# A change to a kernel

A Trainium2 kernel in raw Bass. Each change is traced through the code before it is run; then its result is given, and at the end why.

## The inputs

From the reference program:

~~~python
D_MODEL = 1024
BATCH = 1
SEQ = 2048
DEPTH = 2
CHUNK = 64
N_META = 16
Q_BLOCK = 128
N_MIXERS = 2
MLA_HEADS = 16
QK_NOPE = 64
QK_ROPE = 32
V_HEAD = 64
Q_LORA = 384
KV_LORA = 256
MLA_WIDTH = MLA_HEADS * V_HEAD
MLA_IN = Q_LORA + KV_LORA + QK_ROPE + MLA_WIDTH
ROPE_BASE = 10000.0
CONV_WIDTH = D_MODEL
CONV_K = 3
CONV_IN = 4 * CONV_WIDTH
DN_ALPHA = (2 * DEPTH) ** 0.25
DN_BETA = (8 * DEPTH) ** -0.25
N_MLA_LAYERS = (DEPTH + 1) // 2
N_CONV_LAYERS = DEPTH // 2
LN_EPS = 1e-5
RMS_EPS = 1e-6
NEG_INF = -1e30
kernel_name = 'chunked_mla_shortconv_deepnorm_trunk'
_drawn_inputs = setup_inputs
def setup_inputs(seed: int = 0) -> dict:
    key = jax.random.key(seed)
    ks = jax.random.split(key, 20)
    f32 = jnp.float32
    nrm = lambda k, shape, s: jax.random.normal(k, shape, f32) * s
    x = nrm(ks[0], (BATCH, SEQ, D_MODEL), 1.0)
    offset = jax.random.randint(ks[1], (BATCH, 1), 0, 8, dtype=jnp.int32) * CHUNK
    positions = (offset + jnp.arange(SEQ, dtype=jnp.int32)[None, :]).astype(jnp.int32)
    meta_tokens = nrm(ks[2], (N_META, D_MODEL), 1.0)
    ln_g = 1.0 + nrm(ks[3], (DEPTH, D_MODEL), 0.02)
    ln_b = nrm(ks[4], (DEPTH, D_MODEL), 0.02)
    mla_w_in = nrm(ks[5], (N_MLA_LAYERS, D_MODEL, MLA_IN), D_MODEL ** -0.5)
    mla_q_norm_g = 1.0 + nrm(ks[6], (N_MLA_LAYERS, Q_LORA), 0.02)
    mla_w_uq = nrm(ks[7], (N_MLA_LAYERS, Q_LORA, MLA_HEADS * (QK_NOPE + QK_ROPE)), Q_LORA ** -0.5)
    mla_kv_norm_g = 1.0 + nrm(ks[8], (N_MLA_LAYERS, KV_LORA), 0.02)
    mla_w_uk = nrm(ks[9], (N_MLA_LAYERS, KV_LORA, MLA_HEADS * QK_NOPE), KV_LORA ** -0.5)
    mla_w_uv = nrm(ks[10], (N_MLA_LAYERS, KV_LORA, MLA_HEADS * V_HEAD), KV_LORA ** -0.5 * DN_BETA)
    mla_w_o = nrm(ks[11], (N_MLA_LAYERS, MLA_WIDTH, D_MODEL), MLA_WIDTH ** -0.5 * DN_BETA)
    conv_w_in = nrm(ks[12], (N_CONV_LAYERS, D_MODEL, CONV_IN), D_MODEL ** -0.5)
    conv_w = nrm(ks[13], (N_CONV_LAYERS, CONV_K, CONV_WIDTH), CONV_K ** -0.5)
    conv_w_out = nrm(ks[14], (N_CONV_LAYERS, CONV_WIDTH, D_MODEL), CONV_WIDTH ** -0.5 * DN_BETA)
    return {'x': x, 'positions': positions, 'meta_tokens': meta_tokens,
            'ln_g': ln_g, 'ln_b': ln_b,
            'mla_w_in': mla_w_in, 'mla_q_norm_g': mla_q_norm_g, 'mla_w_uq': mla_w_uq,
            'mla_kv_norm_g': mla_kv_norm_g, 'mla_w_uk': mla_w_uk, 'mla_w_uv': mla_w_uv,
            'mla_w_o': mla_w_o,
            'conv_w_in': conv_w_in, 'conv_w': conv_w, 'conv_w_out': conv_w_out}
def setup_inputs(seed=0):
    import zlib
    import numpy as np
    out = dict(_drawn_inputs(seed))
    spreads = {}
    factors = {'meta_tokens': 8.0,
     'mla_w_in': 5.577,
     'mla_q_norm_g': 8.0,
     'mla_w_uq': 6.371,
     'mla_kv_norm_g': 8.0,
     'mla_w_uk': 6.791,
     'mla_w_uv': 5.574,
     'mla_w_o': 5.581}
    for name, (base, spread) in spreads.items():
        noise = np.random.default_rng([zlib.crc32(name.encode()), seed]).standard_normal(out[name].shape)
        drawn = base * np.exp(spread * noise) if base else spread * noise
        out[name] = __import__('jax').numpy.asarray(drawn.astype(out[name].dtype))
    for name, factor in factors.items():
        out[name] = (out[name] * factor).astype(out[name].dtype)
    return out
~~~

## The kernel

This version passes the check below. Parts that the changes do not touch are left out, as marked.

~~~python
import concourse.bass as bass
import numpy as np
from concourse import mybir
from collections import namedtuple
from contextlib import ExitStack
F32 = mybir.dt.float32
F32R = mybir.dt.float32r
I32 = mybir.dt.int32
ALU = mybir.AluOpType
ACT = mybir.ActivationFunctionType
AX = mybir.AxisListType.X
P = 128
D = 1024
KD = D // P
SEQ, META = 2048, 16
# ... lines 16 to 18 left out
HEADS, NOPE, ROPE, VH = 16, 64, 32, 64
PAIRS = HEADS // 2
QL, KVL = 384, 256
KQ, KKV = QL // P, KVL // P
# ... lines 23 to 27 left out
HALF = 512
NT = SEQ // P
# ... lines 30 to 43 left out
CA = 258
NCA = T // CA
# ... lines 46 to 52 left out
    tiles = [(0, META)] + [(META + P * b, P) for b in range(SEQ // P)]
    return [(t0, n) for t0, n in tiles if c * CA < t0 + n <= c * CA + CA]
def outputs_of(kind, g):
# ... lines 56 to 59 left out
    keys = [("k", m, None, "ACT" if m % 2 else "DVE") for m in range(PAIRS)]
    return keys + [("v", b, half, "ACT") for b in range(len(value_tiles(g))) for half in range(2)]
OUTS = [(kind, g) + o for kind, g in STEPS_P if kind != "p" for o in outputs_of(kind, g)]
# ... lines 63 to 65 left out
STAGE = 8
def stage_slots():
    slot, stores, after, at = [], [0] * STAGE, [], 0
    last, queries_stored = [None] * STAGE, []
    for o in OUTS:
        n = 2 if o[2] in "vr" else 1
        at = (at + n - 1) // n * n % STAGE
# ... lines 73 to 81 left out
        at = (at + n) % STAGE
    return slot, after, [16 * n for n in stores], queries_stored
SLOT, SLOT_AFTER, STORED, QUERIES_STORED = stage_slots()
W_BIG = [("x", m) for m in range(3)] + [("uk", k) for k in range(KKV)] + [("uv", k) for k in range(KKV)] + \
        [("x", m) for m in range(3, 8)]
PIECES = [(name, n, i % 2 * 2, 2) for i, (name, n) in enumerate(W_BIG)] + \
# ... lines 88 to 92 left out
    last, loads, free, value = [-1] * 4, [0] * 4, [], []
    for i, (_, _, q, n) in enumerate(PIECES):
# ... lines 95 to 111 left out
def load_queries(sp, raw, h, queries, semaphore, parts=range(3)):
    qn_d, qc_d, qs_d = queries
    at = 32 * (h % 4)
    of = qn_d[h // 2, 64 * (h % 2):64 * (h % 2) + 64, :], qc_d[h // 4, at:at + 32, :], qs_d[h // 4, at:at + 32, :]
    for n in parts:
        sp.dma_start(raw[(0, 64, 96)[n]:(64, 96, P)[n], :], of[n]).then_inc(semaphore, 16)
def load_values(sp, raw_v, h, v_d, semaphore, parts=range(3)):
    cols = slice(h * VH, h * VH + VH)
    blocks = raw_v.rearrange("p (b d) -> p b d", d=VH)
# ... lines 121 to 126 left out
def stage_p(nc, own, dram):
# ... lines 128 to 130 left out
    stored = own.stored
    with ExitStack() as ctx:
        sb = lambda n, s, d=F32: ctx.enter_context(nc.sbuf_tensor(n, s, d))
        sem = lambda n: ctx.enter_context(nc.semaphore(n))
# ... lines 135 to 137 left out
        banks = ctx.enter_context(nc.psum_tensor("p_banks", [P, 8, HALF], F32))
# ... lines 139 to 146 left out
        first_in, first_hi, first_split = (sem("p_first_" + n) for n in ("in", "hi", "split"))
# ... lines 148 to 168 left out
        def piece_to(i, lo):
            name, n, _, _ = PIECES[i]
# ... lines 171 to 175 left out
        def stage_of(r, rows=P):
            return stage[0:rows, SLOT[r] * CA:SLOT[r] * CA + (HALF if OUTS[r][2] == "v" else CA)]
        def bank_of(r, rows=P):
# ... lines 179 to 189 left out
        def _(sp):
            def load_piece(i):
                if PIECE_FREE[i]:
                    sp.wait_ge(w_split, PIECE_FREE[i])
                name, n, q, _ = PIECES[i]
# ... lines 195 to 201 left out
            def store(r):
                kind, g, what, m, half, _ = OUTS[r]
                sp.wait_ge(taken[TAKER[r]], TAKEN[r])
                if what == "v":
                    t0, rows = value_tiles(g)[m]
# ... lines 207 to 270 left out
        def _(pool):
# ... lines 272 to 283 left out
        def _(act):
# ... lines 285 to 315 left out
            def take(r):
                rows = rows_of(r)
# ... lines 318 to 322 left out
            def split_half_x0(n):
                act.wait_ge(x0_in[n], 16)
                nc.scalar.activation(x_hi[:, 0, 4 * n:4 * n + 4], x_raw[:, 4 * n:4 * n + 4, :], ACT.Copy).then_inc(xh_done, 1)
            def first_keys():
                act.wait_ge(first_in, FIRST_KEYS)
                act.wait_ge(made, OUTS_OF["o", LAST_P][-1] + 1)
                nc.scalar.activation(k_hi[:, 0, :], rot[:, :], ACT.Copy).then_inc(first_hi, 1)
                nc.scalar.activation(k_hi[64:P, 1, :], rot[64:P, :], ACT.Copy).then_inc(first_hi, 1)
            def first_queries():
                act.wait_ge(first_in, FIRST_KEYS + 48)
                nc.scalar.activation(q_hi[:, 0, :], rot[:, :], ACT.Copy).then_inc(first_hi, 1)
# ... lines 334 to 340 left out
            for kind, g in STEPS_P:
                if kind == "p":
                    if g == 0:
                        continue
                    if g == 1:
# ... lines 346 to 350 left out
                        for half in range(2):
                            for part in range(2):
                                nc.scalar.activation(rot[64 * part:64 * part + 32, half * HALF_T:half * HALF_T + HALF_T],
                                                     ang[64 * half + 32 * part:64 * half + 32 * part + 32, :], ACT.Sin).then_inc(sined, 1)
# ... lines 355 to 361 left out
                else:
# ... lines 363 to 366 left out
                    keys = g < NCA
# ... lines 368 to 390 left out
        def _(pe):
# ... lines 392 to 422 left out
            def make(r):
                kind, g, what, m, half, _ = OUTS[r]
                rows = rows_of(r)
# ... lines 426 to 433 left out
                elif what == "v":
                    t0, _ = value_tiles(g)[m]
# ... lines 436 to 472 left out
        def _(dve):
# ... lines 474 to 492 left out
            def keep_key():
                dve.wait_ge(proj, 3)
                dve.wait_ge(angle_step, 1)
                nc.vector.tensor_copy(kt, banks[:, 2, 0:CA]).then_inc(k_turned, 1)
# ... lines 497 to 511 left out
            def mean_taken(g):
                dve.wait_ge(mean, g + 1)
                nc.vector.tensor_scalar(ms, banks[:, 3, 0:CA], RMS_EPS, None, ALU.add).then_inc(ms_done, 1)
# ... lines 515 to 520 left out
            def normalise(g):
                n, first = tiles_of(g), 0 if g < NCA else KKV
# ... lines 523 to 528 left out
            def take(r):
                dve.wait_ge(made, r + 1)
                for s, n in SLOT_AFTER[r]:
                    dve.wait_ge(stored[s], n)
# ... lines 533 to 539 left out
            def split_half_x0(n):
                dve.wait_ge(xh_done, n + 1)
                part = slice(4 * n, 4 * n + 4)
                ins = nc.vector.tensor_tensor(x_lo[:, 0, part], x_raw[:, part, :], x_hi[:, 0, part].bitcast(F32), ALU.subtract)
                ins.then_inc(x_split, 1)
            def first_keys():
                dve.wait_ge(first_hi, 2)
                nc.vector.tensor_tensor(k_lo[:, 0, :], rot[:, :], k_hi[:, 0, :].bitcast(F32), ALU.subtract).then_inc(first_split, 1)
                nc.vector.tensor_tensor(k_lo[64:P, 1, :], rot[64:P, :], k_hi[64:P, 1, :].bitcast(F32), ALU.subtract).then_inc(first_split, 1)
            def first_queries():
                dve.wait_ge(first_hi, 3)
                nc.vector.tensor_tensor(q_lo[:, 0, :], rot[:, :], q_hi[:, 0, :].bitcast(F32), ALU.subtract).then_inc(first_split, 1)
# ... lines 552 to 560 left out
            for kind, g in STEPS_P:
# ... lines 562 to 602 left out
                if g >= NCA:
# ... lines 604 to 619 left out
                    continue
                first = 1
                for r in mine[0:first]:
# ... lines 623 to 625 left out
                for r in mine[first:first + 1]:
# ... lines 627 to 629 left out
                for r in mine[first + 1:first + 2]:
                    take(r)
                split_weights(extra[0:2])
                for r in mine[first + 2:first + 3]:
# ... lines 634 to 637 left out
                for r in mine[first + 3:first + 4]:
# ... lines 639 to 641 left out
                for r in mine[first + 4:]:
                    take(r)
PSLOTS = 14
Own = namedtuple("Own", "region big_hi big_lo rot work small w_raw x_raw stage means gains rope small_b raw_v o_b o_t p ident stored o_out r_out gate_out meta meta_in")
GROUND_P = 2 * P + KKV + KQ + 3
def own_memory(nc, ctx, outer, ident, ground, big_hi, big_lo):
    sb = lambda n, s, d=F32: ctx.enter_context(nc.sbuf_tensor(n, s, d))
    sem = lambda n: outer.enter_context(nc.semaphore(n))
    region = sb("region", [P, 8 * T], F32R)
    sizes = [T, 2 * KQ * CA, 6 * CA, 4 * HALF, KD * CA, STAGE * CA]
    arena = ground[:, 0:sum(sizes)]
    rot, work, small, w_raw, x_raw, stage = (arena[:, sum(sizes[:n]):sum(sizes[:n + 1])] for n in range(6))
    raw_v = work[:, 0:(NT + 1) * VH]
    o_b, o_t = (arena[:, at:at + 2 * P + META] for at in (T + (NT + 1) * VH, T + (NT + 1) * VH + 2 * P + META))
    p = arena[:, sum(sizes) - PSLOTS * HALF:].rearrange("p (a b) -> p a b", b=HALF)
    means, g_sb, rc = (ground[:, sum(sizes) + at:sum(sizes) + to] for at, to in ((0, 2 * P), (2 * P, 2 * P + KKV + KQ), (2 * P + KKV + KQ, GROUND_P)))
    return Own(region, big_hi, big_lo, rot, work, small, w_raw, x_raw, stage, means.rearrange("p (a c) -> p a c", c=P), g_sb, rc, ground[:, sum(sizes):], raw_v, o_b, o_t, p, ident,
               [sem(f"stored{i}") for i in range(STAGE)],
               [sem(f"o_out{i}") for i in range(2)], sem("r_out"), sem("gate_out"), work[:, 2 * P:2 * P + (KD + 3) * META].rearrange("p (a t) -> p a t", t=META), sem("meta_in"))
# ... lines 661 to 663 left out
UNIT_CHUNKS = [(2,), (2, 2), (3, 3), (2, 3, 3), (3, 3, 4), (3, 3, 3, 3), (3, 3, 4, 4), (3, 3, 3, 3, 4)]
UNITS = len(UNIT_CHUNKS)
RING, MAXCH = 5, 5
META_TILE = NT
# ... lines 668 to 679 left out
LAG = {"T": 9, "P": 6, "H": 6, "C": 1, "L": 10, "A": 2}
def blocks_of(u, x):
    b0 = sum(UNIT_CHUNKS[u][:x])
    return ([(0, META, 0)] if x == 0 else []) + [(META + P * b, P, b + 1) for b in range(b0, b0 + UNIT_CHUNKS[u][x])]
def tile_blocks(u, j, x):
    if j == META_TILE:
# ... lines 686 to 691 stand in the diff
    return (0, META) if j == META_TILE else (META + P * j, P)
def tile_columns(u, j):
    first = 2 * P if j == META_TILE else P * (j % 2)
    return slice(first, first + tile_tokens(j)[1])
def chunk_count(u, j):
    return 1 if j == META_TILE else len(UNIT_CHUNKS[u])
SCORES = [(h, u, j, x) for h in range(HEADS) for u in range(UNITS) for j in unit_tiles(u) for x in range(chunk_count(u, j))]
SCORE_AT = {s: n for n, s in enumerate(SCORES)}
PRODUCTS = [(h, u, x) for h in range(HEADS) for u in range(UNITS) for x in range(len(UNIT_CHUNKS[u]))]
# ... lines 701 to 706 stand in the diff
PRODUCTS_PER_HEAD = len(PRODUCTS) // HEADS
def same_parity(n):
    return n // 2 + 1 + (n // UNITS + 1 if n % 2 == 0 else 0)
def steps(order):
    count = {}
    lagging = [n < LAG.get(letter, 0) for i, letter in enumerate(order) for n in [order[:i].count(letter)]]
    first = [letter for letter, late in zip(order, lagging) if not late]
    last = [letter for letter, late in zip(order, lagging) if late]
    out = []
    for letter in first + list(order) * (HEADS - 1) + last:
# ... lines 717 to 725 left out
FIRST_STAGED = (PSLOTS * HALF - STAGE * CA) // HALF
def stage_b(nc, own, dram):
    k_d, v_d, queries, z_d, w_o, o_d, r_d, g_d = dram
    ident, wo_hi, wo_lo, raw, raw_v, p, o_b, o_t = own.ident, own.big_hi, own.big_lo, own.rot, own.raw_v, own.p, own.o_b, own.o_t
    stored = own.stored
    k_hi, k_lo, q_hi, q_lo = first_parts(own)
    raw_w = own.work[:, 0:D]
    with ExitStack() as ctx:
        sb = lambda n, s, d=F32: ctx.enter_context(nc.sbuf_tensor(n, s, d))
        sem = lambda n: ctx.enter_context(nc.semaphore(n))
        v = sb("b_v", [P, 2, NT + 1, 2 * VH], F32R)
        pt_hi, pt_lo = sb("b_pt_hi", [P, 2, 8 * P], F32R), sb("b_pt_lo", [P, 2, 8 * P], F32R)
        sizes = [2 * MAXCH, 8, 2 * (NT + 1) * MAXCH, 2 * (NT + 1), 1]
        cmax, nmax, csum, r_sb, zero = (own.small_b[:, sum(sizes[:i]):sum(sizes[:i + 1])] for i in range(5))
        cmax, r_sb = (a.rearrange("p (a b) -> p a b", a=2) for a in (cmax, r_sb))
        csum = csum.rearrange("p (a b c) -> p a b c", a=2, c=MAXCH)
        banks = ctx.enter_context(nc.psum_tensor("b_ring", [P, RING, HALF], F32))
        tb = ctx.enter_context(nc.psum_tensor("b_transposed", [P, 2, 4, P], F32))
        ob = ctx.enter_context(nc.psum_tensor("b_o_ps", [P, HALF], F32))
# ... lines 745 to 750 stand in the diff
        scores, m_done, exps = sem("b_scores"), sem("b_m_done"), sem("b_exps")
        t_done, pt_hi_done, pt_split, pv_done = sem("b_t_done"), sem("b_pt_hi_done"), sem("b_pt_split"), sem("b_pv_done")
        o_copied, o_done, o_out = sem("b_o_copied"), sem("b_o_done"), own.o_out
        r_done, r_out, dve_step = sem("b_r_done"), own.r_out, sem("b_dve_step")
        r_turned, r_copied = sem("b_r_turned"), sem("b_r_copied")
        r_t = own.work[0:NT + 1, 0:P]
        gate_in, weighted, gated, sums_set = (sem("b_" + n) for n in ("gate_in", "weighted", "gated", "sums_set"))
        gate_out = own.gate_out
        block = ctx.enter_context(nc.Block())
        raw_v_blocks = raw_v.rearrange("p (b d) -> p b d", d=VH)
        half = lambda n: slice(64 * (n % 2), 64 * (n % 2) + 64)
        unit_width = lambda n: 2 * P + META if n % UNITS == 0 else 2 * P
# ... lines 763 to 768 stand in the diff
        def _(sp):
            def next_keys(h):
                if h:
                    sp.wait_ge(q_split, h)
                if h >= 3:
                    sp.wait_ge(gate_out, 16 * (2 * h - 4))
                sp.dma_start(raw[0:64, :], k_d[(h + 1) // 2, 64 * ((h + 1) % 2):64 * ((h + 1) % 2) + 64, :]).then_inc(raw_in, 16)
            def next_queries(h, parts):
                sp.wait_ge(k_split, h + 1)
# ... lines 778 to 784 stand in the diff
                    sp.wait_ge(v_split, h)
                load_values(sp, raw_v, h + 1, v_d, raw_v_in, parts)
            def next_weights(h):
                sp.wait_ge(v_split, h + 1)
                sp.dma_start(raw_w, w_o[h]).then_inc(raw_v_in, 16)
            def output(n):
                h, u = n // UNITS, n % UNITS
                sp.wait_ge(o_done, n + 1)
                rows = o_d[h // 2, 64 * (h % 2):64 * (h % 2) + 64, :]
                t0 = META + 2 * P * u
                sp.dma_start(rows[:, t0:t0 + 2 * P], o_t[half(n), 0:2 * P]).then_inc(o_out[n % 2], 16)
                if u == 0:
                    sp.dma_start(rows[:, 0:META], o_t[half(n), 2 * P:]).then_inc(o_out[n % 2], 16)
            def sums(h):
                sp.wait_ge(r_done, h + 1)
                sp.dma_start(r_d[h:h + 1, META:T].rearrange("a (j p) -> p (a j)", p=P), r_sb[:, h % 2, 0:NT], allow_slow_non_contiguous=True).then_inc(r_out, 16)
                sp.dma_start(r_d[h:h + 1, 0:META].rearrange("a p -> p a"), r_sb[0:META, h % 2, NT:], allow_slow_non_contiguous=True).then_inc(r_out, 16)
            def last_sums():
                sp.wait_ge(r_copied, 1)
                sp.dma_start(r_d[HEADS - 1:HEADS, META:T].rearrange("a (j p) -> (a j) p", p=P), r_t[0:NT, :]).then_inc(r_out, 16)
                sp.dma_start(r_d[HEADS - 1:HEADS, 0:META], r_t[NT:NT + 1, 0:META]).then_inc(r_out, 16)
            def meta_tile():
                sp.wait_ge(gate_out, 16 * (2 * HEADS - 4))
                sp.dma_start(own.meta[:, 0:KD - 1], g_d[0:KD - 1, :, 0:META].rearrange("k p t -> p k t")).then_inc(own.meta_in, 16)
                sp.dma_start(own.meta[:, META_GATE], z_d[KD - 1, :, 0:META]).then_inc(own.meta_in, 16)
                for n in range(2):
                    sp.wait_ge(o_out[0], 16 * same_parity((HEADS - 1 - n) * UNITS))
                sp.dma_start(own.meta[:, META_LAST], o_d[KD - 1, :, 0:META]).then_inc(own.meta_in, 16)
            def meta_sums():
                sp.wait_ge(r_out, 32 * HEADS)
                for e in range(2):
                    sp.dma_start(own.meta[64 * e:64 * e + 64, META_SUMS], r_d[HEADS - 2 + e:HEADS - 1 + e, 0:META].to_broadcast([64, META])).then_inc(own.meta_in, 16)
            def ungated(m):
                pair = m // 4
                if m == 0:
                    for s in range(STAGE):
                        sp.wait_ge(stored[s], STORED[s])
                if m % 4 == 0:
                    sp.wait_ge(r_out, 32 * (2 * pair + 2))
                    sp.wait_ge(o_out[0], 16 * same_parity((2 * pair + 2) * UNITS - 2))
                    sp.wait_ge(o_out[1], 16 * same_parity((2 * pair + 2) * UNITS - 1))
                if m:
                    sp.wait_ge(gate_out, 16 * m)
                sp.wait_ge(q_split, min(m // 2 + 3, HEADS - 1))
                sp.dma_start(raw_gate[:, 0], o_d[pair, :, gate_cols(m)]).then_inc(gate_in, 16)
                sp.dma_start(raw_gate[:, 1], z_d[pair, :, gate_cols(m)]).then_inc(gate_in, 16)
                for e in range(2):
                    sp.dma_start(raw_gate[64 * e:64 * e + 64, 2], r_d[2 * pair + e:2 * pair + e + 1, gate_cols(m)].to_broadcast([64, GATE])).then_inc(gate_in, 16)
# ... lines 833 to 835 left out
            for h in range(HEADS):
                for u in range(UNITS):
                    if u == 0 and h + 1 < HEADS:
                        next_keys(h)
                    if u == 2 and h + 1 < HEADS:
                        next_queries(h, (0,))
                    if u == 3 and h + 1 < HEADS:
                        next_queries(h, (1, 2))
                        next_values(h, (0, 1))
                    if u == 4 and h + 1 < HEADS:
# ... lines 846 to 856 left out
                    if h == HEADS - 1 and u == UNITS - 1:
# ... lines 858 to 860 left out
                    output(h * UNITS + u)
# ... lines 862 to 864 left out
        def _(pool):
            nc.gpsimd.memset(zero[:, :], 0.0).then_inc(zero_set, 1)
            pool.wait_ge(zero_set, 1)
            nc.gpsimd.memset(csum[:, :, 0:META_TILE, :], 0.0).then_inc(sums_set, 1)
            nc.gpsimd.memset(csum[:, :, META_TILE, :], 0.25).then_inc(sums_set, 1)
# ... lines 870 to 874 left out
            none = zero[:, 0:1].to_broadcast([P, 2 * VH])
            for par in range(2):
                nc.gpsimd.tensor_tensor(v[:, par, 0, :], none, none, ALU.add).then_inc(sums_set, 1)
# ... lines 878 to 883 left out
            def split_keys(h):
# ... lines 885 to 887 left out
                hi_then(round_hi(nc, k_hi[0:64, h % 2, :], raw[0:64, :], zero[0:64, :]))
                nc.gpsimd.tensor_tensor(k_lo[0:64, h % 2, :], raw[0:64, :], k_hi[0:64, h % 2, :].bitcast(F32), ALU.subtract).then_inc(k_split, 1)
                pool.wait_ge(k_split, h)
            def split_queries(h):
                pool.wait_ge(raw_in, queries_loaded(h))
                hi_then(round_hi(nc, q_hi[:, h % 2, :], raw[:, :], zero))
                nc.gpsimd.tensor_tensor(q_lo[:, h % 2, :], raw[:, :], q_hi[:, h % 2, :].bitcast(F32), ALU.subtract).then_inc(q_split, 1)
                pool.wait_ge(q_split, h)
            def split_values(h):
                pool.wait_ge(raw_v_in, 48 * h + 16 * min(h - 1, WO_PIECES))
                if h >= 2:
                    pool.wait_ge(pv_done, PRODUCTS_PER_HEAD * (h - 1))
# ... lines 900 to 905 stand in the diff
                pool.wait_ge(raw_v_in, 48 * (k + 1) + 16 * (k + 1))
# ... lines 907 to 913 stand in the diff
                    split_queries(h + 1)
                    split_values(h + 1)
                if h >= 2:
                    gate(2 * h - 4)
                if h < WO_PIECES:
# ... lines 919 to 922 left out
        def _(act):
            act.wait_ge(sums_set, 4)
            nc.scalar.activation(v[:, 0, 1:, 0:VH], raw_v_blocks[:, 1:], ACT.Copy).then_inc(first_hi, 1)
            nc.scalar.activation(v[0:META, 0, 0, 0:VH], raw_v_blocks[0:META, 0], ACT.Copy).then_inc(first_hi, 1)
            for letter, n in SCALAR_STEPS:
                if letter == "E":
                    h, u, j, x = SCORES[n]
                    rows, w = tile_tokens(j)[1], sum(b[1] for b in tile_blocks(u, j, x))
                    tile = TILE_NUMBER[h, u, j]
                    if x == 0:
                        act.wait_ge(m_done, tile + 1)
                    if n == FIRST_STAGED:
                        for s in range(STAGE):
# ... lines 936 to 942 stand in the diff
                    if n == LAST_SUMS_AT:
                        act.wait_ge(r_turned, 1)
# ... lines 945 to 955 stand in the diff
                    nc.scalar.activation(o_b[half(n), 0:w], ob[64:P, 0:w], ACT.Copy).then_inc(o_copied, 1)
        @block.tensor
        def _(pe):
            pe.wait_ge(tb_set, 1)
            for letter, n in TENSOR_STEPS:
                if letter == "S":
                    h, u, j, x = SCORES[n]
                    if n and n % PER_HEAD == 0:
                        pe.wait_ge(q_split, h)
                    if n >= RING:
                        pe.wait_ge(exps, n - RING + 1)
                    t0, rows = tile_tokens(j)
                    blocks = tile_blocks(u, j, x)
                    k0, w = blocks[0][0], sum(b[1] for b in blocks)
                    split_matmul(nc, banks[0:rows, n % RING, 0:w], q_hi[:, h % 2, t0:t0 + rows], q_lo[:, h % 2, t0:t0 + rows],
                                 k_hi[:, h % 2, k0:k0 + w], k_lo[:, h % 2, k0:k0 + w], True, True).then_inc(scores, 1)
                elif letter == "T":
                    if n == LAST_SUMS_AT:
# ... lines 974 to 1009 stand in the diff
            steps = [0]
            def then(ins):
                steps[0] += 1
                ins.then_inc(dve_step, 1)
                dve.wait_ge(dve_step, steps[0])
            nc.vector.memset(tb[:, :, :, :], 0.0).then_inc(tb_set, 1)
# ... lines 1016 to 1021 stand in the diff
                    dve.wait_ge(r_out, 32 * (h - 1))
# ... lines 1023 to 1028 stand in the diff
                    if n % PER_HEAD == RING + 3 and h:
                        inverse_sums(h - 1)
                    rows, w, chunks = tile_tokens(j)[1], sum(b[1] for b in tile_blocks(u, j, x)), chunk_count(u, j)
                    tile, bank = TILE_NUMBER[h, u, j], banks[:, n % RING]
                    dve.wait_ge(scores, n + 1)
                    if x == chunks - 1 and j != META_TILE:
                        then(nc.vector.memset(bank[0:64, w - 64:w], MASKED))
                    top = nmax[0:rows, tile % 8:tile % 8 + 1] if chunks == 1 else cmax[0:rows, tile % 2, x:x + 1]
                    ins = nc.vector.tensor_reduce(top, bank[0:rows, 0:w], AX, ALU.max, negate=(chunks == 1))
                    if chunks == 1:
                        ins.then_inc(m_done, 1)
                    elif x == chunks - 1:
                        then(ins)
# ... lines 1042 to 1053 stand in the diff
                    w = unit_width(n)
                    dve.wait_ge(o_copied, n + 1)
                    if n >= 2:
                        dve.wait_ge(o_out[n % 2], 16 * same_parity(n - 2))
                    nc.vector.tensor_tensor(o_t[half(n), 0:w], ob[0:64, 0:w], o_b[half(n), 0:w], ALU.add).then_inc(o_done, 1)
NTC = TP // P
def half_stats(nc, y, stats, half):
    nc.vector.bn_stats(stats[:, 6 * half:6 * half + 6], y[:, half * HALF:half * HALF + HALF])
def row_variance(nc, dve, then, y, stats, var_done):
    dve.drain()
    then(nc.vector.bn_aggr(stats[:, 12:14], stats[:, 0:12]))
    nc.vector.tensor_scalar(stats[:, 14:15], stats[:, 13:14], LN_EPS, None, ALU.add).then_inc(var_done, 1)
def inverse_deviation(nc, dve, then, stats, rooted, root_count):
# ... lines 1067 to 1070 left out
    then(nc.vector.tensor_scalar(stats[:, 17:18], stats[:, 17:18], -0.5, 1.5, ALU.mult, ALU.add))
    then(nc.vector.tensor_tensor(stats[:, 16:17], stats[:, 16:17], stats[:, 17:18], ALU.mult))
def normalise_rows(nc, then, y, stats, gb, affined):
    then(nc.vector.scalar_tensor_tensor(y, y, stats[:, 12:13], gb[0], ALU.subtract, ALU.mult))
    nc.vector.scalar_tensor_tensor(y, y, stats[:, 16:17], gb[1], ALU.mult, ALU.add).then_inc(affined, 1)
# ... lines 1076 to 1078 left out
WD = 344
# ... lines 1080 to 1088 left out
MADE_AT = {nm: i + 1 for i, nm in enumerate(DORDER)}
FIRST_USE = [m for n, m in DORDER if n == 0]
FIRST_AT = {0: 7, 1: 4, 4: 3}
SECOND_AT = {j + 2: m for j, m in enumerate(FIRST_USE)}
next_of = lambda n: n + 1 if n and n + 1 < NPAIRS else None
WORDER = [(0, m) for m in FIRST_USE[:4]]
for i, (n, m) in enumerate(DORDER):
    in_order = ((0, FIRST_AT.get(i)), (1, SECOND_AT.get(i)), (next_of(n), m))
    WORDER += [(k, part) for k, part in in_order if k is not None and part is not None]
SUM_PART_AT = {1: 5, 5: 6, 6: 7, 7: 3}
rows_step = lambda p, j: MADE_AT[PER_PASS * p - 1, 1] + 2 * j
ROWS_AT = {rows_step(p, j): (p, m) for p in range(1, PASSES) for j, m in enumerate(FIRST_USE)}
W_AT = {nm: i + 1 for i, nm in enumerate(WORDER)}
W_SUM = {5: 0, 6: 1, 7: 2, 3: 3}
H_SUM = {5: 0, 6: 1, 7: 2, 4: 3}
GROUND = max(T + 2 * KQ * CA + 6 * CA + 4 * HALF + KD * CA + STAGE * CA + GROUND_P, KD * 2 * WD + 3 * KH * WD + 4 * KH * P)
# ... lines 1105 to 1123 left out
def stage_cde(nc, ident, ground, big, o_out, r_out, gate_out, meta, meta_in, dram):
    x_rows, og_d, o_d, z_d, r_d, ln, h_d, h_t_d, w_conv, taps_d, s_d, g_d, w_out, ln_e, out = dram
    wo_hi, wo_lo = (big[:, n * KD * D:(n + 1) * KD * D].rearrange("p (k c) -> p k c", c=D) for n in range(2))
    with ExitStack() as ctx:
        sb = lambda n, s, d=F32: ctx.enter_context(nc.sbuf_tensor(n, s, d))
        sem = lambda n: ctx.enter_context(nc.semaphore(n))
        part = lambda a, at, n: a[:, at:at + n]
        rows_first = sb("d_rows_first", [P, 4 * KH * WD], F32R)
        gt, g_tiles = sb("c_gt", [P, 4 * KD * P], F32R), sb("c_g", [P, 3 * KD * P], F32R)
        small, tiles = sb("c_small", [P, 9 * P]), sb("c_tiles", [P, 6 * D])
# ... lines 1134 to 1138 left out
        rows, y = ([part(tiles, (2 * i + n) * D, D) for i in range(3)] for n in range(2))
# ... lines 1140 to 1154 left out
        banks = ctx.enter_context(nc.psum_tensor("cd_banks", [P, 8, HALF], F32))
# ... lines 1156 to 1164 left out
        bank = lambda n, m: banks[:, BANK[m][n % 2], 0:WD]
# ... lines 1166 to 1193 left out
        first, second = slice(0, WD), slice(WD, 2 * WD)
# ... lines 1195 to 1207 left out
        def load_sums(queue, i):
            t0, n = tokens(i)
            for e in range(2):
                queue.dma_start(r_in[64 * e:64 * e + 64, i % 3, 0:n], r_d[HEADS - 2 + e:HEADS - 1 + e, t0:t0 + n].to_broadcast([64, n])).then_inc(g_loaded[i % 3], 16)
        @block.sync
        def _(sp):
            def load(i):
                t0, n = tokens(i)
                if i == 1:
                    sp.wait_ge(gate_out, 16 * (2 * HEADS - 4))
# ... lines 1218 to 1221 left out
                if i == 2:
                    sp.wait_ge(r_out, 32 * HEADS)
                if i >= 2:
                    load_sums(sp, i)
                if i == 1:
                    sp.wait_ge(o_out[0], 16 * same_parity(HEADS * UNITS - 2))
                    sp.wait_ge(o_out[1], 16 * same_parity(HEADS * UNITS - 3))
                if i == NTC - 2:
                    sp.wait_ge(o_out[1], 16 * same_parity(HEADS * UNITS - 1))
                sp.dma_start(last_in[:, i % 3, 0:n], o_d[KD - 1, :, t0:t0 + n]).then_inc(g_loaded[i % 3], 16)
            def load_rows(i):
# ... lines 1233 to 1235 left out
                sp.dma_start(rows[i % 3][0:n], x_rows[t0:t0 + n, :]).then_inc(rows_in[i % 3], 16)
# ... lines 1237 to 1265 left out
            sp.dma_start(gb_ln, ln.to_broadcast([P, 2, D])).then_inc(ln_in, 16)
# ... lines 1267 to 1340 left out
            sp.dma_start(e_gb, ln_e.to_broadcast([P, 2, D])).then_inc(e_ln_in, 16)
# ... lines 1342 to 1348 left out
            for half in range(2):
                cols = slice(half * HALF, half * HALF + HALF)
                sp.wait_ge(e_last_affined, half + 1)
                sp.dma_start(out[SEQ - P:SEQ, cols], e_y[:, 1, cols]).then_inc(e_rows_out[1], 16)
# ... lines 1353 to 1355 left out
        def _(act):
            def gate_hi(i):
# ... lines 1358 to 1361 left out
                nc.scalar.activation(gt_hi[:, i % 2, 0:KD - 1, 0:n], gated_raw(i)[:, :, 0:n], ACT.Copy).then_inc(gt_hi_done, 1)
                act.wait_ge(gated, i + 1)
                nc.scalar.activation(gt_hi[:, i % 2, KD - 1, 0:n], last_raw(i)[:, 0:n], ACT.Copy).then_inc(gt_hi_done, 1)
# ... lines 1365 to 1368 left out
            def turn(i):
# ... lines 1370 to 1372 left out
                for half in range(2):
                    act.wait_ge(th_done, 2 * i + half + 1)
                    nc.scalar.activation(ht[:, i % 2, 4 * half:4 * half + 4, 0:n],
                                         h_ps(i, half).rearrange("p (k t) -> p k t", t=P)[:, :, 0:n], ACT.Copy).then_inc(ht_done, 1)
                act.wait_ge(ht_done, 2 * i + 2)
                act.dma_start(h_t_d[:, :, at_row(i):at_row(i) + n].rearrange("k p t -> p k t"), ht[:, i % 2, :, 0:n]).then_inc(ht_out[i % 2], 16)
            def weights_hi(n, m):
# ... lines 1380 to 1387 left out
                nc.scalar.activation(w_hi[m], w_of(n, m), ACT.Copy).then_inc(w_hi_done, 1)
            def rows_hi(p, m):
# ... lines 1390 to 1401 left out
                nc.scalar.activation(h_hi[m], h_of(m), ACT.Copy).then_inc(h_hi_done, 1)
            def copy(n, m):
# ... lines 1404 to 1409 left out
                nc.scalar.activation(u[:, i], bank(n, m), ACT.Copy).then_inc(u_copied, 1)
# ... lines 1411 to 1495 left out
        def _(pe):
            def project(i):
                n = tokens(i)[1]
                pe.wait_ge(gt_split, 2 * i + 2)
                for half in range(2):
                    if i >= 2:
                        pe.wait_ge(y_done, 2 * (i - 2) + half + 1)
                    cols = slice(half * HALF, half * HALF + HALF)
# ... lines 1504 to 1507 left out
            def project_last(i):
                pe.wait_ge(gt_split, 2 * i + 2)
                pe.wait_ge(y_done, 2 * (i - 2) + 2)
                for k in range(KD):
                    for half in range(2):
                        cols = slice(half * HALF, half * HALF + HALF)
# ... lines 1514 to 1536 left out
            for n, m in DORDER:
# ... lines 1538 to 1557 left out
                for k in range(KH):
                    cols = slice(k * P, k * P + P)
# ... lines 1560 to 1580 left out
        def _(dve):
# ... lines 1582 to 1598 left out
            def residual(i):
# ... lines 1600 to 1604 left out
                for half in range(2):
                    cols = slice(half * HALF, half * HALF + HALF)
# ... lines 1607 to 1698 left out
            def later_norm(i, par, last=False):
# ... lines 1700 to 1707 left out
                for half in range(2):
                    cols = slice(half * HALF, half * HALF + HALF)
# ... lines 1710 to 1715 left out
                if last:
                    for half in range(2):
                        cols = slice(half * HALF, half * HALF + HALF)
# ... lines 1719 to 1811 left out
    for at in (0, 64):
# ... lines 1813 to 1835 left out
def program(nc, ins, out):
# ... lines 1837 to 1842 left out
    with ExitStack() as ctx:
        ident = ctx.enter_context(nc.sbuf_tensor("identity", [P, P], F32))
# ... lines 1845 to 1864 left out
~~~

## The check

Each version is built for the chip and then run in the instruction-level simulator with its race detector on. The run must end, and the outputs must be finite and agree with the reference within bounds. A version can fail by a data race, a semaphore race, a deadlock, NaN or inf, wrong values, a read of memory that it has not written, or a refusal by the build. The simulator fills memory that was never written with NaN and refuses most reads of bytes that still belong to an earlier tile. The race detector takes semaphore waits and drains, with what follows from them, as order. Queue order serves between TensorE's matmuls and transposes, except in the row-tile case below; on another engine it does not order a compute instruction's write after an earlier compute instruction's read, whatever the distance. It also counts as data races, when nothing orders them, two engines on one PSUM bank and 32-partition quadrant, reads included; two matmuls from different row tiles of one tiling mode into one bank and quadrant; and two Pool instructions in which different Q7 cores both read or both write the same 16 partitions, the cores being counted from each operand's start partition. A wait on an engine's compute instruction covers its earlier compute instructions. Most reads of SBUF or PSUM bytes last written under another tensor's name are refused, padding included.

## Change 1, to the kernel above

~~~diff
--- before.py
+++ after.py
@@ -686,6 +686,9 @@
         return blocks_of(u, 0)[:1]
     blocks = blocks_of(u, x)
     return blocks[:-1] if j % 2 == 0 and x == len(UNIT_CHUNKS[u]) - 1 else blocks
+def turned_blocks(u, j, x):
+    blocks = tile_blocks(u, j, x)
+    return blocks[1:] if x == 0 and j != META_TILE and j % 2 == 0 else blocks
 def unit_tiles(u):
     return ([META_TILE] if u == 0 else []) + [2 * u, 2 * u + 1]
 def tile_tokens(j):
@@ -701,6 +704,12 @@
 TURNED = [(SCORE_AT[h, u, j, x], g) for g, (h, u, x) in enumerate(PRODUCTS) for j in unit_tiles(u) if x < chunk_count(u, j)]
 TURNED_AT = {n: k for k, (n, _) in enumerate(TURNED)}
 LAST_TURNED = [max(k for k, (_, gg) in enumerate(TURNED) if gg == g) for g in range(len(PRODUCTS))]
+META_COPIED = 32
+COPIES = [(SCORE_AT[h, u, 2 * u, 0], SCORE_AT[h, u, 2 * u + 1, 0]) for h in range(HEADS) for u in range(UNITS)]
+COPIES_AT = {max(TURNED_AT[odd] - 3, 0): n for n, (even, odd) in enumerate(COPIES)}
+COPY_OF = {even: n for n, (even, odd) in enumerate(COPIES)}
+def tile_first(j, x):
+    return META_COPIED if x == 0 and j != META_TILE and j % 2 else 0
 UNIT_ENDS = [g for g, (h, u, x) in enumerate(PRODUCTS) if x == len(UNIT_CHUNKS[u]) - 1]
 TILE_NUMBER = {t: n for n, t in enumerate((h, u, j) for h in range(HEADS) for u in range(UNITS) for j in unit_tiles(u))}
 PER_HEAD = len(SCORES) // HEADS
@@ -745,6 +754,7 @@
         raw_in, raw_v_in = sem("b_raw_in"), sem("b_raw_v_in")
         zero_set, tb_set = sem("b_zero_set"), sem("b_tb_set")
         first_hi, first_split, hi_done = sem("b_first_hi"), sem("b_first_split"), sem("b_hi_done")
+        v_repeated, meta_copied = sem("b_v_repeated"), sem("b_meta_copied")
         keys_loaded = lambda h: 64 * (h - 1) + 16
         queries_loaded = lambda h: 64 * h
         k_split, q_split, v_split, wo_split = sem("b_k_split"), sem("b_q_split"), sem("b_v_split"), sem("b_wo_split")
@@ -763,6 +773,9 @@
         def turned(pt, g, u, blocks):
             w = unit_width(u)
             return pt[:, g % 2, 0:blocks * w].rearrange("p (c q) -> p c q", q=w)
+        def turned_tile(pt, g, u, j, x):
+            first = len(tile_blocks(u, j, x)) - len(turned_blocks(u, j, x))
+            return turned(pt, g, u, len(tile_blocks(u, j, x)))[:, first:, tile_columns(u, j)]
         raw_gate = raw[:, :].rearrange("p (a t) -> p a t", t=GATE)
         gate_cols = lambda m: slice(m % 4 * GATE, m % 4 * GATE + GATE)
         @block.sync
@@ -778,7 +791,7 @@
                 load_queries(sp, raw, h + 1, queries, raw_in, parts)
             def next_values(h, parts):
                 if h == 0:
-                    sp.wait_ge(first_split, 2)
+                    sp.wait_ge(first_split, 3)
                 elif h <= WO_PIECES:
                     sp.wait_ge(wo_split, h)
                 else:
@@ -900,6 +913,8 @@
                 hi_then(nc.gpsimd.tensor_tensor(v[0:META, h % 2, 0, 0:VH], raw_v_blocks[0:META, 0], zero[0:META, 0:1].to_broadcast([META, VH]), ALU.add))
                 hi_then(round_hi(nc, v[:, h % 2, 1:, 0:VH], raw_v_blocks[:, 1:], zero))
                 hi_then(nc.gpsimd.tensor_tensor(v[0:META, h % 2, 0, VH:], raw_v_blocks[0:META, 0], v[0:META, h % 2, 0, 0:VH].bitcast(F32), ALU.subtract))
+                nc.gpsimd.tensor_tensor(v[META_COPIED:META_COPIED + META, h % 2, 0, :], v[0:META, h % 2, 0, :].bitcast(F32), zero[0:META, 0:1].to_broadcast([META, 2 * VH]), ALU.add).then_inc(v_repeated, 1)
+                pool.wait_ge(v_repeated, h)
                 nc.gpsimd.tensor_tensor(v[:, h % 2, 1:, VH:], raw_v_blocks[:, 1:], v[:, h % 2, 1:, 0:VH].bitcast(F32), ALU.subtract).then_inc(v_split, 1)
                 pool.wait_ge(v_split, h)
             def split_weights(k):
@@ -907,7 +922,7 @@
                 hi_then(round_hi(nc, wo_hi[:, k], raw_w, zero))
                 nc.gpsimd.tensor_tensor(wo_lo[:, k], raw_w, wo_hi[:, k].bitcast(F32), ALU.subtract).then_inc(wo_split, 1)
                 pool.wait_ge(wo_split, k + 1)
-            pool.wait_ge(first_split, 2)
+            pool.wait_ge(first_split, 3)
             for h in range(HEADS):
                 if h + 1 < HEADS:
                     split_keys(h + 1)
@@ -936,7 +951,10 @@
                             act.wait_ge(stored[s], STORED[s])
                     if n >= PSLOTS:
                         act.wait_ge(t_done, TURNED_AT[n - PSLOTS] + 1)
-                    nc.scalar.activation(p[0:rows, n % PSLOTS, 0:w], banks[0:rows, n % RING, 0:w], ACT.Exp,
+                    if n - PSLOTS in COPY_OF:
+                        act.wait_ge(meta_copied, COPY_OF[n - PSLOTS] + 1)
+                    at = tile_first(j, x)
+                    nc.scalar.activation(p[0:rows, n % PSLOTS, at:at + w], banks[0:rows, n % RING, 0:w], ACT.Exp,
                                          bias=nmax[0:rows, tile % 8:tile % 8 + 1],
                                          accum_out=csum[0:rows, h % 2, j, x:x + 1]).then_inc(exps, 1)
                 elif letter == "H":
@@ -945,11 +963,11 @@
                         nc.scalar.activation(r_t, banks[0:NT + 1, 0, 0:P], ACT.Copy).then_inc(r_copied, 1)
                     s, g = TURNED[n]
                     _, u, j, x = SCORES[s]
-                    nb, rows = len(tile_blocks(u, j, x)), tile_tokens(j)[1]
+                    nb, rows = len(turned_blocks(u, j, x)), tile_tokens(j)[1]
                     act.wait_ge(t_done, n + 1)
                     if g >= 2:
                         act.wait_ge(pv_done, g - 1)
-                    nc.scalar.activation(turned(pt_hi, g, u, nb)[:, :, tile_columns(u, j)], tb[:, n % 2, 0:nb, 0:rows], ACT.Copy).then_inc(pt_hi_done, 1)
+                    nc.scalar.activation(turned_tile(pt_hi, g, u, j, x), tb[:, n % 2, 0:nb, 0:rows], ACT.Copy).then_inc(pt_hi_done, 1)
                 else:
                     w = unit_width(n)
                     act.wait_ge(pv_done, UNIT_ENDS[n] + 1)
@@ -974,36 +992,51 @@
                         pe.wait_ge(r_done, HEADS)
                         nc.tensor.transpose(banks[0:NT + 1, 0, 0:P], r_sb[:, (HEADS - 1) % 2, :], ident[:, :]).then_inc(r_turned, 1)
                     s, _ = TURNED[n]
-                    _, u, j, x = SCORES[s]
+                    h, u, j, x = SCORES[s]
                     rows = tile_tokens(j)[1]
                     pe.wait_ge(exps, s + 1)
                     if n >= 2:
                         pe.wait_ge(pt_split, n - 1)
-                    col = 0
-                    for c, (_, keys, _) in enumerate(tile_blocks(u, j, x)):
-                        last = nc.tensor.transpose(tb[0:keys, n % 2, c, 0:rows], p[0:rows, s % PSLOTS, col:col + keys], ident[0:rows, 0:rows])
+                    blocks = turned_blocks(u, j, x)
+                    col = META * (len(tile_blocks(u, j, x)) - len(blocks)) + tile_first(j, x)
+                    for c, (_, keys, vb) in enumerate(blocks):
+                        if vb == 0 and j != META_TILE:
+                            pe.wait_ge(meta_copied, UNITS * h + u + 1)
+                            last = nc.tensor.transpose(tb[0:META_COPIED + META, n % 2, c, 0:rows], p[:, s % PSLOTS, 0:META_COPIED + META], ident[:, :])
+                        else:
+                            last = nc.tensor.transpose(tb[0:keys, n % 2, c, 0:rows], p[0:rows, s % PSLOTS, col:col + keys], ident[0:rows, 0:rows])
                         col += keys
                     last.then_inc(t_done, 1)
                 else:
                     h, u, x = PRODUCTS[n]
                     if n % PRODUCTS_PER_HEAD == 0:
                         if h == 0:
-                            pe.wait_ge(first_split, 2)
+                            pe.wait_ge(first_split, 3)
                         else:
                             pe.wait_ge(v_split, h)
                     if x == 0 and n:
                         pe.wait_ge(o_done, h * UNITS + u)
                     blocks = blocks_of(u, x)
-                    part_of = lambda c: slice(P if n in UNIT_ENDS and c == len(blocks) - 1 else 0,
-                                              2 * P + META if blocks[c][1] == META and u == 0 else 2 * P)
+                    meta = blocks[0][2] == 0
+                    order = [1, (0, 0), 2, (0, 1)] + list(range(3, len(blocks))) if meta else range(len(blocks))
+                    def products(pt, high):
+                        for c in order:
+                            if isinstance(c, int):
+                                part = slice(P if n in UNIT_ENDS and c == len(blocks) - 1 else 0, 2 * P)
+                                last = nc.tensor.matmul(ob[:, part], v[:, h % 2, blocks[c][2], :], turned(pt, n, u, len(blocks))[:, c, part],
+                                                        start=(high and x == 0 and c == 1), stop=(not high and n in UNIT_ENDS and c == len(blocks) - 1))
+                                continue
+                            at = META_COPIED * c[1]
+                            last = nc.tensor.matmul(ob[:, P * c[1]:P * c[1] + P], v[at:at + META, h % 2, 0, :], turned(pt, n, u, len(blocks))[at:at + META, 0, P:2 * P],
+                                                    start=False, stop=False)
+                            if u == 0 and c[1] == 0:
+                                cols = tile_columns(u, META_TILE)
+                                nc.tensor.matmul(ob[:, cols], v[0:META, h % 2, 0, :], turned(pt, n, u, len(blocks))[0:META, 0, cols], start=False, stop=False)
+                        return last
                     pe.wait_ge(pt_hi_done, LAST_TURNED[n] + 1)
-                    for c, (k0, keys, vb) in enumerate(blocks):
-                        nc.tensor.matmul(ob[:, part_of(c)], v[:, h % 2, vb, :], turned(pt_hi, n, u, len(blocks))[:, c, part_of(c)],
-                                         start=(x == 0 and c == 0), stop=False)
+                    products(pt_hi, True)
                     pe.wait_ge(pt_split, LAST_TURNED[n] + 1)
-                    for c, (k0, keys, vb) in enumerate(blocks):
-                        last = nc.tensor.matmul(ob[:, part_of(c)], v[:, h % 2, vb, :], turned(pt_lo, n, u, len(blocks))[:, c, part_of(c)],
-                                                start=False, stop=(n in UNIT_ENDS and c == len(blocks) - 1))
+                    last = products(pt_lo, False)
                     last.then_inc(pv_done, 1)
         @block.vector
         def _(dve):
@@ -1016,6 +1049,8 @@
             dve.wait_ge(first_hi, 2)
             nc.vector.tensor_tensor(v[:, 0, 1:, VH:], raw_v_blocks[:, 1:], v[:, 0, 1:, 0:VH].bitcast(F32), ALU.subtract).then_inc(first_split, 1)
             nc.vector.tensor_tensor(v[0:META, 0, 0, VH:], raw_v_blocks[0:META, 0], v[0:META, 0, 0, 0:VH].bitcast(F32), ALU.subtract).then_inc(first_split, 1)
+            dve.wait_ge(first_split, 2)
+            nc.vector.tensor_copy(v[META_COPIED:META_COPIED + META, 0, 0, :], v[0:META, 0, 0, :].bitcast(F32)).then_inc(first_split, 1)
             def inverse_sums(h):
                 dve.wait_ge(exps, PER_HEAD * (h + 1))
                 if h >= 2:
@@ -1023,6 +1058,15 @@
                 nc.vector.reduce_sum(r_sb[:, h % 2, 0:NT], csum[:, h % 2, 0:NT, :], axis=AX)
                 then(nc.vector.reduce_sum(r_sb[:, h % 2, NT:], csum[:, h % 2, NT:, 0:1], axis=AX))
                 nc.vector.reciprocal(r_sb[:, h % 2, :], r_sb[:, h % 2, :]).then_inc(r_done, 1)
+            def copy_meta(k):
+                even, odd = COPIES[k]
+                dve.wait_ge(exps, even + 1)
+                if FIRST_STAGED <= odd < PSLOTS:
+                    for s in range(STAGE):
+                        dve.wait_ge(stored[s], STORED[s])
+                if odd >= PSLOTS:
+                    dve.wait_ge(t_done, TURNED_AT[odd - PSLOTS] + 1)
+                nc.vector.tensor_copy(p[:, odd % PSLOTS, 0:META_COPIED], p[:, even % PSLOTS, 0:META_COPIED]).then_inc(meta_copied, 1)
             for letter, n in VECTOR_STEPS:
                 if letter == "M":
                     h, u, j, x = SCORES[n]
@@ -1042,12 +1086,14 @@
                         nc.vector.tensor_reduce(nmax[0:rows, tile % 8:tile % 8 + 1], cmax[0:rows, tile % 2, 0:chunks], AX, ALU.max,
                                                 negate=True).then_inc(m_done, 1)
                 elif letter == "L":
+                    if n in COPIES_AT:
+                        copy_meta(COPIES_AT[n])
                     if n == len(TURNED) - SUMS_BEFORE:
                         inverse_sums(HEADS - 1)
                     s, g = TURNED[n]
                     _, u, j, x = SCORES[s]
-                    nb, rows = len(tile_blocks(u, j, x)), tile_tokens(j)[1]
-                    hi, lo = (turned(pt, g, u, nb)[:, :, tile_columns(u, j)] for pt in (pt_hi, pt_lo))
+                    nb, rows = len(turned_blocks(u, j, x)), tile_tokens(j)[1]
+                    hi, lo = (turned_tile(pt, g, u, j, x) for pt in (pt_hi, pt_lo))
                     dve.wait_ge(pt_hi_done, n + 1)
                     nc.vector.tensor_tensor(lo, tb[:, n % 2, 0:nb, 0:rows], hi.bitcast(F32), ALU.subtract).then_inc(pt_split, 1)
                 else:
~~~

### Trace

1. The hunks in order.
- `turned_blocks` drops the meta block for even tiles at x=0.
- `META_COPIED=32`, `COPIES`, `COPIES_AT`, `COPY_OF` and `tile_first` shift an odd tile's x=0 probabilities by 32 columns in its p slot.
- Two semaphores are added: `v_repeated` and `meta_copied`.
- `turned_tile` picks the written part of pt.
- SP, Pool and PE now wait `first_split` 3.
- Pool repeats v rows 0:16 at rows 32:48. DVE does so for head 0.
- ACT's Exp gets an offset and a `meta_copied` wait. Its Copy goes to `turned_tile`.
- PE's transpose of an odd meta block takes 48 columns over 128 rows. The ob products are reordered, with K=16 matmuls at rows 0 and 32.
- DVE gains `copy_meta` before some L steps, and its L step uses `turned_tile`.

2. Layout of p. An odd tile's Exp writes `at:at + w` with at=32. The largest x=0 chunk is 3 blocks, so w=16+384=400 and the end is 432, inside a 512 slot. `copy_meta` fills columns 0:32 from the even slot. The narrowest even tile has w=16+128=144, so those 32 columns are written.

3. Transposes. Even x=0: col=16, blocks from 1. Odd x=0: col starts at 32, the special transpose reads 0:48, then col becomes 48. Meta tile: col 0, else-branch. For x>0, col is 0. After the special transpose, tb rows 0:16 hold the even tile's meta probabilities by query and rows 32:48 the odd tile's. Rows 48:128 hold the memset or older finite data and are not used in the products.

4. Products. Is every output column served once? Column range 0:P gets v[0:16] times pt[0:16, 0, P:2P], the even tile. P:2P gets v[32:48] times pt[32:48, 0, P:2P], the odd tile. Meta queries get cols 256:272 from rows 0:16. For u=0 the blocks are meta,1,2: order 1 (0:256, start), (0,0), meta, 2 (128:256), (0,1). The start clears the bank's bits, so the meta columns, written next without start, overwrite, and the low pass adds. `part` is now at most 2P, so meta columns of blocks c≥1 are not read. pt block 0 columns 0:P are neither written nor read. Values match the old sum.

5. Stop flag: in u=0, the low pass puts stop on c=2 and then (0,1) follows without it. The Trainium skill's "PSUM — Partial Sum Buffer" says the last flag has no observable effect. The old code already read columns 0:P that never saw a stop. The flag does not change the sum.

6. Row tiles. (0,0) uses row tile 0 and (0,1) row tile 32, both K=16, M=128, into ob on all quadrants: a race if adjacent. Between them stands c=2, a K=128 matmul of another mode, always present because each first chunk has at least 2 blocks. From the high pass's (0,1) to the low pass's (0,0) stands c=1, also full. The meta-query matmul shares tile 0 with (0,0). In the next unit c=1 comes first again. No two tiles of one mode meet without a full matmul between.

7. v rows 32:48, head 0. Pool's zeroing counts `sums_set` to 4, which ACT waits for before the two `first_hi` increments. DVE waits those, writes the low parts, waits `first_split` 2, then copies: RAW and WAW covered. PE waits 3. Pool's later rewrites and SP's raw_v load wait 3 too. The destination is F32R and the source holds rounded values, so the copy changes nothing.

8. v rows 32:48, heads 1..15. The previous Pool write is in `hi_then`, whose body is left out. The chain in the passing code already needs it to wait, since the VH: line reads the result of an earlier line. The repeat's output starts at 32, so core 0 writes partitions that core 2 serves elsewhere. Afterwards comes `pool.wait_ge(v_repeated, h)`, with count h at parameter h (1..15). Head h−2's reads are closed by `pv_done` for h≥2. Head 1 uses parity 1, whose zeroing lies behind `first_split`. PE's `v_split` wait covers the repeat.

9. p slots, WAR. Even slot: the next Exp there, even+14, waits `COPY_OF[...]+1`. Odd slot: the copy waits `t_done` for odd−14. The next Exp waits `t_done` of odd, and that transpose waited `UNITS*h+u+1`, equal to the copy's index plus one. Can a copy write a slot that an earlier copy read, odd'−14=even? Adjacent units give 2c+c' at most 13 (4,4,5), or 12 across heads, so at least a whole unit lies between. By then DVE has passed L(odd) for that earlier copy, whose `pt_hi_done` follows the PE wait on it. Ordered.

10. First trips. Head 0 scores: meta 0, evens 1,3,7,11, odds 2,5,9,14. FIRST_STAGED=(7168−2064)//512=9. Odd 9 waits all `stored`; odds 2 and 5 lie below the stage; odd 14 waits T of score 0. p starts at 11336−7168=4168, past o_t's end 3696. Copy keys: TURNED_AT[odd] is 2,4,8,12, so keys 0,1,5,9. No two collide; a later u=0 gives start−1 and its u=1 start+1.

11. Deadlock? Let t=TURNED_AT[odd], t=even+1. The copy sits before L(t−3), about DVE slot t+7 with lag 10. It needs E(even), 8 slots earlier. It also needs T(odd−14), whose index is at most t−2. With L up to t−4 done, `pt_split` permits T up to t−2. T(t) comes at PE slot t+9, after S(t+7) that DVE needs; S(t+7) needs E only up to t+2. E(even+14) waits the copy 6 slots later than the copy's place. The exact letter order is left out, but the margins are at least 2 slots. ACT's H at lag 6 blocks on T(t), and DVE reaches the copy needing H up to t−4. No cycle appears.

12. tb and pt reuse. PE waits `pt_split`, n−1. ACT waits `pv_done`, g−1. `turned_tile` uses the full block count, and strides agree with the readers: for an even tile whose last block is dropped, w stays the same. `nb` equals the slice's block count.

13. Legality. lhsT and rhs both start at 32, with output from 0. Cross-partition copies start at 0 or 32. Pool touches only SBUF. The special transpose has 128 rows, a 128-square identity and a 48×128 output. The semaphore total cannot be formed, but only two are added.

14. Forecast: a pass. The riskiest new access is the pair of K=16 matmuls into ob, closed by `order = [1, (0, 0), 2, (0, 1)]`. Next is the p-slot reuse, closed by `if n - PSLOTS in COPY_OF`. The remaining doubt is in the hidden letter order.

Verdict before the run: it passes the check (chance of passing: 78 in 100).

### Result

The version failed with a data race.

~~~text
PsumBankConflict: PSUM bank conflict (core 0): PE WRITE(b_o_ps) and the earlier PE WRITE(b_o_ps) both use PSUM bank 7, partitions 0-31, and nothing orders them: the earlier instruction is PE instruction #4244 and engine PE is only synchronized with PE instructions through #4227. PSUM collision: two Tensor Engine matmuls from different row tiles (stationary operands at SBUF partitions 0 and 32, tiling mode 32x128) write the same PSUM bank quadrant (partitions 0-127 and 0-127) without ordering. The PE array runs different row tiles of one tiling mode concurrently; on trn2 this is NRT error 1004 (PSUM_COLLISION) at 4 or more fp32 columns per matmul and silently wrong sums at 1-2 columns.
Prior Instruction I-13108 :  PE Matmult out=[dt.float32@b_o_ps_set+256:[[512, 128], [1, 16]]] in=[dt.float32r@b_pt_hi_set+256:[[2048, 16], [1, 16]], dt.float32r@b_v_set:[[4352, 16], [1, 128]]] start_tensor_calc=False stop_tensor_calc=False tile_size=(32, 128) tile_position=(0, 0) 
Current Instruction I-13110 :  PE Matmult out=[dt.float32@b_o_ps_set+128:[[512, 128], [1, 128]]] in=[dt.float32r@b_pt_hi_set+65664:[[2048, 16], [1, 128]], dt.float32r@b_v_set+139264:[[4352, 16], [1, 128]]] start_tensor_calc=False stop_tensor_calc=False tile_size=(32, 128) tile_position=(32, 0) 
~~~

## Trying a fix

The prior instruction, I-13108, is the 16-column meta-query product at `ob` column 256, on row tile 0. The current one, I-13110, is `(0, 1)` at column 128, on row tile 32 because `at` is 32. `order` puts only the full-height c=2 product between them. Both use tiling mode 32x128 and bank 7, and PE is synchronized with itself only through #4227, before #4244. Step 6 wrongly took the intervening matmul for an order. The same slip lies between the high pass's `(0, 1)` and the low pass's `(0, 0)`: `pt_split` does not follow these products. The repair must wait on completion at all three crossings within a unit. Between units the chain `pv_done`, `o_copied`, `o_done` already serves, so the low `(0, 1)` keeps only its `pv_done` increment where it is last.

~~~diff
--- before.py
+++ after.py
@@ -756,4 +756,5 @@
         first_hi, first_split, hi_done = sem("b_first_hi"), sem("b_first_split"), sem("b_hi_done")
         v_repeated, meta_copied = sem("b_v_repeated"), sem("b_meta_copied")
+        row_tile_done = sem("b_row_tile_done")
         keys_loaded = lambda h: 64 * (h - 1) + 16
         queries_loaded = lambda h: 64 * h
@@ -1028,9 +1029,13 @@
                                 continue
                             at = META_COPIED * c[1]
+                            if not high or c[1]:
+                                pe.wait_ge(row_tile_done, 3 * (UNITS * h + u) + 2 * (not high) + c[1])
                             last = nc.tensor.matmul(ob[:, P * c[1]:P * c[1] + P], v[at:at + META, h % 2, 0, :], turned(pt, n, u, len(blocks))[at:at + META, 0, P:2 * P],
                                                     start=False, stop=False)
                             if u == 0 and c[1] == 0:
                                 cols = tile_columns(u, META_TILE)
-                                nc.tensor.matmul(ob[:, cols], v[0:META, h % 2, 0, :], turned(pt, n, u, len(blocks))[0:META, 0, cols], start=False, stop=False)
+                                last = nc.tensor.matmul(ob[:, cols], v[0:META, h % 2, 0, :], turned(pt, n, u, len(blocks))[0:META, 0, cols], start=False, stop=False)
+                            if high or c[1] == 0:
+                                last.then_inc(row_tile_done, 1)
                         return last
                     pe.wait_ge(pt_hi_done, LAST_TURNED[n] + 1)
~~~

Each unit increments `row_tile_done` three times, and the waits ask for 3n+1, 3n+2 and 3n+3, each produced earlier on PE, so they cannot deadlock. At u=0 the increment sits on the meta-query product and covers `(0, 0)` before it. The total is 384. The costs are one more semaphore, whose total is not printed, and later faults that the first one hid, chiefly a deadlock in the left-out letter order or a race on p slots. Chance of passing: 83 in 100.

The patched version stopped with an error in the simulator.

~~~text
RuntimeError: I-13119: start=False matmul into b_o_ps outside an open accumulation group in that PSUM bank (none started, already stopped, or the data belongs to another group): missing start=True?
~~~

### A second try, on top of the first

The run shows that the first fault is gone: no bank conflict is reported, and the stop lies beyond I-13110. A second fault, hidden by it, now shows. Counting on from I-13106 as c=1, with the waits numbered too, I-13119 is the low pass's `(0, 1)` at head 0, u=0. There `blocks` has three entries, so c=2 equals `len(blocks) - 1`, and this product is in `UNIT_ENDS`: c=2 carries stop. `order` then issues `(0, 1)` with `start=False` into the closed group. Step 5 excused this by the flag's silence on hardware, but the simulator keeps the group's state. The stop belongs on the last entry of `order`. Only u=0 has a meta chunk that also ends its unit, so every other unit keeps its stop where it was.

~~~diff
--- before.py
+++ after.py
@@ -1026,5 +1026,5 @@
                                 part = slice(P if n in UNIT_ENDS and c == len(blocks) - 1 else 0, 2 * P)
                                 last = nc.tensor.matmul(ob[:, part], v[:, h % 2, blocks[c][2], :], turned(pt, n, u, len(blocks))[:, c, part],
-                                                        start=(high and x == 0 and c == 1), stop=(not high and n in UNIT_ENDS and c == len(blocks) - 1))
+                                                        start=(high and x == 0 and c == 1), stop=(not high and n in UNIT_ENDS and c == order[-1]))
                                 continue
                             at = META_COPIED * c[1]
@@ -1032,5 +1032,5 @@
                                 pe.wait_ge(row_tile_done, 3 * (UNITS * h + u) + 2 * (not high) + c[1])
                             last = nc.tensor.matmul(ob[:, P * c[1]:P * c[1] + P], v[at:at + META, h % 2, 0, :], turned(pt, n, u, len(blocks))[at:at + META, 0, P:2 * P],
-                                                    start=False, stop=False)
+                                                    start=False, stop=(not high and n in UNIT_ENDS and c == order[-1]))
                             if u == 0 and c[1] == 0:
                                 cols = tile_columns(u, META_TILE)
~~~

At u=0 the group now opens at the high c=1 and closes at the low `(0, 1)`, over columns 128:256, where the earlier code's stop also fell. For a non-meta chunk `order[-1]` is `len(blocks) - 1`, as before. No wait, address or product changes. The remaining risk is what neither run reached: later heads, the Pool's repeat of v, p-slot reuse and the left-out letter order. Chance of passing: 82 in 100.

The patched version passed the check.

The passing run confirms both mends together; the patched version was not run on a chip, and the stop hunk was not run without the waits, which alone did not pass. The waits cure the row-tile fault. The stop hunk satisfies the simulator's group state and changes no sum. PE now waits three times in each unit for the completion of its own meta products. The change's 48-column transposes and repeated rows of `v` all stay.

## Why change 1 failed

The deciding rule is the check's: queue order serves between TensorE instructions, except across row tiles of one tiling mode into one PSUM bank and quadrant. Those need a wait on completion or a drain between them, and a full-height matmul between them supplies neither. Before the change every product into `ob` took `v` and `pt` over all 128 rows, so no second row tile existed there.

The runs showed a second rule. For the products into `ob`, the simulator lets a matmul without start add only to an open accumulation group, so here the stop has to fall on the last product issued into the group. Before the change, the block that carried it was issued last.

The skill page on PSUM says that an overlap of row tiles in one bank and quadrant raises error 1004 on trn2. Whether tiles 0 and 32 can still overlap with a K=128 matmul between them was not run, so these runs leave harm on a chip open.

The trace in hindsight. Step 6 went wrong. It found the right pair, then closed it with "No two tiles of one mode meet without a full matmul between", although the check takes semaphore waits and drains as order. It passed the two passes' pair in the same way. Its claim about the next unit holds, but through the `o_done` wait, not through block 1.

Step 5 saw the stop on c=2 with `(0, 1)` after it, and judged it by the sum on hardware alone. The old code's columns without a stop were no parallel: there nothing was issued into the group after its stop. The build and the simulator are part of the check, and the simulator refused the late product.

Step 14 then named `order = [1, (0, 0), 2, (0, 1)]` as the closing line. The patched version keeps that order, but needs the waits and the moved stop beside it. The slot counts of steps 9 and 10 recount correctly.

To carry over. When a change splits matmuls into different row tiles of one tiling mode that write one PSUM bank and quadrant, look for a semaphore wait or a drain between the row tiles. A full-height matmul issued between them does not count as order for this check. When the change also reorders the products, check that the stop still falls on the last one issued.
